# Adaptive-norm encoder block with dilated and neighbourhood attention and feed-forward

A Trainium2 kernel in Tile, and a series of changes to it. Each change is traced through the code, then its result is given.

The start phase loads two 512-column halves of `xT`, normalises them with column sums taken on `pe`, and modulates them with `am1` and `ada` into high and low `h` tiles. The `ada` columns come from streamed `w_ada` chunks held in the `wada` tag. Projections multiply high and low parts in three terms into PSUM; the two attention branches, the gates and a feed-forward part that combines block products follow, with intermediate results parked in DRAM scratch. Tile supplies the semaphores and hands out the slots of each tag, and `tc.manual_schedule` fixes the code order on the engines it names.

## The inputs

The reference program's inputs, by name, type and shape:

~~~text
x: float32 [1, 1024, 1024]
c: float32 [1, 1024]
w_ada: float32 [1, 1024, 6144]
b_ada: float32 [1, 6144]
g_mix: float32 [1, 1024]
w_in: float32 [1, 1024, 5120]
rel_bias: float32 [32, 8]
na_rpb: float32 [1, 8, 15, 31]
w_branch_dil: float32 [1, 512, 1024]
w_branch_na: float32 [1, 512, 1024]
w_out: float32 [1, 1024, 1024]
g_ffn: float32 [1, 1024]
w_up: float32 [1, 1024, 5632]
conv_w: float32 [1, 3, 5632]
conv_b: float32 [1, 5632]
w_down: float32 [1, 2816, 1024]
g_final: float32 [1024]
~~~

## The kernel

This version passes the check below. Parts that the changes do not touch are left out, as marked.

~~~python
import contextlib
import math
import numpy as np
import concourse.bass as bass
from concourse import mybir
FT = mybir.dt.float32
FR = mybir.dt.float32r
AF = mybir.ActivationFunctionType
OP = mybir.AluOpType
PSUM = bass.MemoryType.PSUM
DRAM = bass.MemoryType.DRAM
S = 1024
D = 1024
KT = 8
FF = 22
EPS = 1e-6
NEG = -1e30
BIG = 3.0e38
G = 3
NA_T0 = (0, 2, 6, 10)
NA_NC = (6, 8, 8, 6)
N_PE = 1
def hybrid_encoder(tc, xT, c, w_ada, small, w_in, p1_bias, p23_bias, na_bias, ln2_mult, ident, w_br, w_out,
                   w_up, w_down, out):
    nc = tc.nc
    act, dve, pool, pe, sp = nc.scalar, nc.vector, nc.gpsimd, nc.tensor, nc.sync
    const = tc.alloc_tile_pool(name="const", bufs=1)
    wpool = tc.alloc_tile_pool(name="w", bufs=2)
    dram = tc.alloc_tile_pool(name="scr", bufs=1, space=DRAM)
    def f(ap):
        return ap.bitcast(FT)
    idt = const.tile([128, 128], FT, name="idt")
    sp.dma_start(idt, ident)
    sm = const.tile([128, 248], FT, name="sm")
    cs = const.tile([128, KT], FT, name="cs")
    sp.dma_start(cs, c)
    ones = const.tile([128, 1], FT, name="ones")
    dve.memset(ones, 1.0)
    ada = const.tile([128, 48], FT, name="ada")
    am1 = const.tile([128, KT], FT, name="am1")
    am2 = const.tile([128, KT], FT, name="am2")
    b_ada, g_mix, g_ffn, g_fin = sm[:, 0:48], sm[:, 48:56], sm[:, 56:64], sm[:, 64:72]
    conv = sm[:, 72:248].rearrange("p (j m) -> p j m", j=4)
    def split(raw, hi, lo, lo_eng):
        act.activation(hi, raw, AF.Copy)
        lo_eng.tensor_tensor(lo, raw, f(hi), OP.subtract)
    def w_load(src):
        raw = wpool.tile([128, KT, 128], FT, name="wraw")
        sp.dma_start(raw, src)
        return raw
    def w_split(raw, lo_eng):
        hi = wpool.tile([128, KT, 128], FR, name="whi")
        lo = wpool.tile([128, KT, 128], FR, name="wlo")
        split(raw, hi, lo, lo_eng)
        return hi, lo
    def weights(src, lo_eng):
        return w_split(w_load(src), lo_eng)
    def product(psum, w, moving, k0=0, n=KT):
        whi, wlo = w
        for k in range(n):
            mhi, mlo = moving(k)
            pe.matmul(psum, whi[:, k0 + k], mhi, start=k == 0, stop=False)
            pe.matmul(psum, whi[:, k0 + k], mlo, start=False, stop=False)
            pe.matmul(psum, wlo[:, k0 + k], mhi, start=False, stop=k == n - 1)
    halves = [slice(0, 512), slice(512, 1024)]
    hpool = tc.alloc_tile_pool(name="h", bufs=1, side="right")
    h = {}
    ps_g = tc.alloc_tile_pool(name="psg", bufs=2, space=PSUM)
    qkpool = tc.alloc_tile_pool(name="qk", bufs=3)
    def add_sums(pcol, sq, first):
        for t in range(4):
            pe.matmul(pcol[:, t:t + 1], sq[:, t * 128:(t + 1) * 128], ones, start=first and t == 0, stop=not first and t == 3,
                      skip_group_check=True)
    def rstd_of(pcol, n):
        r = wpool.tile([128, KT], FT, name="rs", bufs=2)
        dve.tensor_scalar(r[:, :n], pcol[:, :n], 1.0 / D, EPS, OP.mult, OP.add)
        act.activation(r[:, :n], r[:, :n], AF.Sqrt)
        dve.reciprocal(r[:, :n], r[:, :n])
        return r
    def bcast(r, psum_pool, tag, n=4):
        pb = psum_pool.tile([128, 512], FT, name="pbc", tag=tag)
        for t in range(n):
            pe.transpose(pb[:, t * 128:(t + 1) * 128], r[:, t:t + 1].to_broadcast([128, 128]), idt)
        return pb
    def h_tile(dtype=FR):
        return hpool.tile([128, 512], dtype, name="h", bufs=32)
    def ada_load(j):
        wt = []
        for t in range(KT):
            wt.append(work.tile([128, 512], FT, name="wada", bufs=12))
            sp.dma_start(wt[t], w_ada[j][:, t])
        return wt
    def ada_chunk(j, wt, n_pe):
        acc = work.tile([128, 512], FT, name="adacc", bufs=2)
        dve.tensor_scalar(acc, wt[n_pe], cs[:, n_pe:n_pe + 1], None, OP.mult)
        for t in range(n_pe + 1, KT):
            dve.scalar_tensor_tensor(acc, wt[t], cs[:, t:t + 1], acc, OP.mult, OP.add)
        parts = [(wt[t], cs[:, t:t + 1]) for t in range(n_pe)] + [(acc, ones)]
        pa = ps_s.tile([128, 4], FT, name="pada", bufs=1)
        for i, (w, col) in enumerate(parts):
            for m in range(4):
                pe.matmul(pa[:, m:m + 1], w[:, m * 128:(m + 1) * 128], col, start=i + m == 0,
                          stop=i == len(parts) - 1 and m == 3, skip_group_check=True)
        dve.tensor_tensor(ada[:, 4 * j:4 * j + 4], pa, b_ada[:, 4 * j:4 * j + 4], OP.add)
    def x_load(hf):
        x = []
        for k in range(KT):
            x.append(work.tile([128, 512], FT, name="xl", bufs=1) if hf + k == KT else h_tile(FT))
            sp.dma_start(x[k], xT[k][:, halves[hf]])
        return x
    def normalise(x, eng):
        accs = [work.tile([128, 512], FT, name="sq", bufs=2) for _ in range(2)]
        for k in range(KT):
            acc = accs[k // 4]
            sq = work.tile([128, 512], FT, name="mt", bufs=4) if k % 4 else acc
            act.activation(sq, x[k], AF.Square)
            if k % 4:
                eng[k // 4].tensor_tensor(acc, acc, sq, OP.add)
        pcol = ps_s.tile([128, KT], FT, name="pcol")
        add_sums(pcol, accs[0], True)
        add_sums(pcol, accs[1], False)
        pb = bcast(rstd_of(pcol, 4), ps_s, "pbc")
        bc = work.tile([128, 512], FT, name="mt", bufs=4)
        if pool in eng[2:]:
            act.activation(bc, pb, AF.Copy)
        for k in range(KT):
            e = eng[2 + k % 2]
            e.tensor_tensor(x[k], x[k], pb if e is dve else bc, OP.mult)
    def modulate(x, hf, ks, lo_eng):
        for k in ks:
            a, b = am1[:, k:k + 1], ada[:, k:k + 1]
            hi, lo = h[hf, k] = h_tile(), h_tile()
            act.activation(hi, x[k], AF.Identity, bias=b, scale=a)
            t = work.tile([128, 512], FT, name="mt", bufs=4)
            dve.tensor_scalar(t, x[k], a, b, OP.mult, OP.add)
            lo_eng[k % 2].tensor_tensor(lo, t, f(hi), OP.subtract)
    def v_load(br, hv):
        return [w_load(w_in[(8, 20)[br] + 2 * hv + t]) for t in range(2)]
    def v_split(raws):
        hi = work.tile([128, KT, 256], FR, name="vwh")
        lo = work.tile([128, KT, 256], FR, name="vwl")
        for t in range(2):
            cc = slice(t * 128, t * 128 + 128)
            split(raws[t], hi[:, :, cc], lo[:, :, cc], pool)
        return hi, lo
    work = tc.alloc_tile_pool(name="start", bufs=2, reuse_waits="tile")
    ps_s = tc.alloc_tile_pool(name="psst", bufs=1, space=PSUM, reuse_waits="tile")
    sig = work.tile([128, KT], FT, name="sig", bufs=1)
    act.activation(sig, cs, AF.Sigmoid)
    dve.tensor_tensor(cs, cs, sig, OP.mult)
    def am1_part(j):
        ks = slice(4 * j, 4 * j + 4)
        dve.scalar_tensor_tensor(am1[:, ks], ada[:, 8 + 4 * j:12 + 4 * j], 1.0, g_mix[:, ks], OP.add, OP.mult)
    with tc.manual_schedule(engines={sp.engine}):
        x = [x_load(0)]
        sp.dma_start(sm, small)
        normalise(x[0], (dve, dve, dve, pool))
        ada_w = {j: ada_load(j) for j in (2, 0)}
        qk_raw = [w_load(w_in[0]), w_load(w_in[4])]
        ada_chunk(2, ada_w[2], N_PE)
        ada_chunk(0, ada_w[0], N_PE)
        qk_w = [w_split(r, pool) for r in qk_raw]
        ada_w = {j: ada_load(j) for j in (3, 1)}
        x.append(x_load(1))
        am1_part(0)
        modulate(x[0], 0, range(4), (dve, pool))
        ada_chunk(3, ada_w[3], N_PE)
        ada_chunk(1, ada_w[1], N_PE)
        am1_part(1)
        modulate(x[0], 0, range(4, 8), (dve, pool))
        v_w = v_split(v_load(0, 0))
        normalise(x[1], (dve, pool, dve, pool))
        modulate(x[1], 1, range(8), (dve, pool))
        ada_w = {j: ada_load(j) for j in (4, 5)}
    def qk_tiles(br, pr, ws=None):
        qt, kt = ((0, 4), (12, 16))[br]
        qs = [qkpool.tile([128, S], FR, name="qs") for _ in range(2)]
        ks = [qkpool.tile([128, S], FR, name="ks") for _ in range(2)]
        kl = qkpool.tile([128, S], FR, name="kl", bufs=2)
        w = ws[0] if ws else weights(w_in[qt + pr], pool)
        for hf, cols in enumerate(halves):
            p = ps_g.tile([128, 512], FT, name="pj")
            product(p, w, lambda k: h[hf, k])
            for i in range(2):
                a, b = slice(64 * i, 64 * i + 64), slice(64 - 64 * i, 128 - 64 * i)
                if br == 0:
                    parts = [(qs[i][:, cols], p)]
                else:
                    qv = qs[i].rearrange("p (c w r t) -> p r w c t", c=4, w=16, r=4)
                    pv = p.rearrange("p (r w c t) -> p r w c t", r=2, w=16, c=4)
                    parts = [(qv[:, cols.start // 256 + r], pv[:, r]) for r in range(2)]
                for d, pp in parts:
                    act.activation(d[a], pp[a], AF.Copy)
                    dve.tensor_tensor(d[b], pp[a], f(d[a]), OP.subtract)
        qb = []
        if br == 0:
            for i in range(2):
                q = qkpool.tile([128, S], FR, name="qb", bufs=2)
                for r in range(4):
                    pool.tensor_scalar(q.rearrange("p (b r j) -> p r b j", b=8, r=4)[:, r],
                                       f(qs[i][:, 256 * r:256 * r + 256]).rearrange("p (b j) -> p b j", b=8), 1.0, None,
                                       OP.mult)
                qb.append(q)
        w = ws[1] if ws else weights(w_in[kt + pr], pool)
        for hf, cols in enumerate(halves):
            p = ps_g.tile([128, 512], FT, name="pj")
            product(p, w, lambda k: h[hf, k])
            for i in range(2):
                a, b = slice(64 * i, 64 * i + 64), slice(64 - 64 * i, 128 - 64 * i)
                act.activation(ks[i][a, cols], p[a], AF.Copy, scale=0.125)
                act.activation(ks[i][b, cols], p[a], AF.Copy, scale=0.125)
                dve.scalar_tensor_tensor(kl[a, cols], p[a], 0.125, f(ks[i][a, cols]), OP.mult, OP.subtract)
        return qs, ks, kl, qb
    va_s = dram.tile([S, 512], FT, name="vas")
    va_b = dram.tile([9, 128, 512], FT, name="vab")
    vb_c = dram.tile([S, 512], FT, name="vbc")
    vb_s = [dram.tile([64 * n, 512], FT, name=f"vb{cb}") for cb, n in enumerate(NA_NC)]
    g_scr = dram.tile([16, 128, S], FT, name="gs")
    o_scr = [dram.tile([4, 128, S], FT, name=n) for n in ("oa", "ob")]
    def va_load(head, work):
        cc = slice(64 * head, 64 * head + 64)
        vr = work.tile([128, 17, 64], FT, name="vr", bufs=1)
        sp.dma_start(vr[:, 0:8], va_s.rearrange("(t p) n -> p t n", p=128)[:, :, cc])
        sp.dma_start(vr[:, 8:15], va_b[1:8].rearrange("j p n -> p j n")[:, :, cc])
        for x_, j in ((15, 0), (16, 8)):
            sp.dma_start(vr[0:64, x_], va_b[j, 0:64, cc])
        return vr
    def va_chunks(cc):
        v4 = va_s.rearrange("(r t) n -> r t n", r=4)[:, :, cc]
        for r in range(4):
            sp.dma_start(va_b[1:8, 32 * r:32 * r + 32, cc], v4[r, 16:240].rearrange("(j p) n -> j p n", p=32))
        for j, t0 in ((0, 0), (8, 240)):
            sp.dma_start(va_b[j, 0:64, cc].rearrange("(r p) n -> r p n", r=4), v4[:, t0:t0 + 16])
    def vb_load(head, work):
        cc = slice(64 * head, 64 * head + 64)
        vr = work.tile([128, 17, 64], FT, name="vr", bufs=1)
        for cb in range(4):
            n = NA_NC[cb]
            sp.dma_start(vr[:16 * n, 4 * cb:4 * cb + 4], vb_s[cb].rearrange("(g p) n -> p g n", g=4)[:, :, cc])
        return vr
    def vb_chunks(cc):
        for cb in range(4):
            t0, n = NA_T0[cb], NA_NC[cb]
            for r in range(4):
                sp.dma_start(vb_s[cb].rearrange("(w r t) n -> r w t n", r=4, t=n)[r, :, :, cc],
                             vb_c[256 * r:256 * r + 256, cc].rearrange("(w t) n -> w t n", t=16)[:, t0:t0 + n])
    qk = qk_tiles(0, 0, qk_w)
    for br in range(2):
        for hv in range(2):
            hi, lo = v_w if br + hv == 0 else v_split(v_load(br, hv))
            for st in range(8):
                p = ps_s.tile([128, 256], FT, name="pv", bufs=3)
                sc = slice(st % 4 * 128, st % 4 * 128 + 128)
                for k in range(KT):
                    hhi, hlo = (t[:, sc] for t in h[st // 4, k])
                    pe.matmul(p, hhi, hi[:, k], start=k == 0, stop=False)
                    pe.matmul(p, hhi, lo[:, k], start=False, stop=False)
                    pe.matmul(p, hlo, hi[:, k], start=False, stop=k == KT - 1)
                vs = work.tile([128, 256], FT, name="vs", bufs=3)
                act.activation(vs, p, AF.Copy)
                sp.dma_start((va_s, vb_c)[br][st * 128:st * 128 + 128, hv * 256:hv * 256 + 256], vs)
            (va_chunks, vb_chunks)[br](slice(hv * 256, hv * 256 + 256))
            for j in range(2):
                jj = 4 + 4 * br + 2 * hv + j
                ada_chunk(jj, ada_w[jj] if jj < 6 else ada_load(jj), 0)
    dve.scalar_tensor_tensor(am2, ada[:, 32:40], 1.0, g_ffn, OP.add, OP.mult)
    work.release()
    ps_s.release()
    ps_a = tc.alloc_tile_pool(name="psa", bufs=2, space=PSUM, reuse_waits="tile")
    def finish_o(po, dst):
        act.activation(dst, po[64:128], AF.Copy)
        dve.tensor_tensor(dst, po[0:64], dst, OP.add)
    def block_chunks(b):
        lo, hi = 32 * b - 16, 32 * b + 16
        if b == 0:
            return ((16, 48), (0, 16)), 192, 192
        if b == 7:
            return ((240, 256), (208, 240)), 0, 192
        return ((lo, hi), (hi, hi + 32)), 64, 256
    def attend_dil(pr, qk, work):
        qs, ks, kl, qb = qk
        u = [work.tile([128, S], FT, name=n) for n in ("u1", "u23")]
        st = work.tile([128, 2, 4, 8], FT, name="st")
        for i in range(2):
            head = 2 * pr + i
            a = slice(64 * i, 64 * i + 64)
            k4 = ks[i].rearrange("p (r t) -> p r t", r=4)
            l4 = kl.rearrange("p (r t) -> p r t", r=4)
            bt = work.tile([128, 768], FT, name="bias", bufs=2)
            sp.dma_start(bt[:, 0:384], p1_bias[head])
            sp.dma_start(bt[:, 384:768], p23_bias[head])
            pool.tensor_tensor(bt[:, 384:768], bt[:, 384:768], lnm, OP.add)
            vr = va_load(head, work)
            vv = work.tile([128, 17, 128], FR, name="vv")
            for m, cs_ in ((128, slice(0, 15)), (64, slice(15, 17))):
                act.activation(vv[:m, cs_, 0:64], vr[:m, cs_], AF.Copy)
                pool.tensor_tensor(vv[:m, cs_, 64:128], vr[:m, cs_], f(vv[:m, cs_, 0:64]), OP.subtract)
            def softmax(d, bias, pp, mi, li):
                dve.tensor_tensor_reduce(pp, d, bias, -1.0, BIG, OP.add, OP.min, mi)
                act.activation(pp, pp, AF.Exp, bias=mi, scale=-1.0, accum_out=li)
            def split_t(pt, m=128, c0=0, c1=512, tt=None):
                th, tl = tt or (work.tile([128, 512], FR, name="th", bufs=3), work.tile([128, 512], FR, name="tl", bufs=3))
                act.activation(th[:m, c0:c1], pt[:m, c0:c1], AF.Copy)
                dve.tensor_tensor(tl[:m, c0:c1], pt[:m, c0:c1], f(th[:m, c0:c1]), OP.subtract)
                return th, tl
            for r in range(4):
                s = ps_a.tile([128, 512], FT, name="S")
                P = work.tile([128, 2, 256], FT, name="P", bufs=5)
                for g in range(2):
                    d = s[:, 256 * g:256 * g + 256]
                    qc = slice(256 * r + 128 * g, 256 * r + 128 * g + 128)
                    kc = slice(256 * r, 256 * r + 256)
                    pe.matmul(d, qs[i][:, qc], ks[i][:, kc], start=True, stop=False)
                    pe.matmul(d, qs[i][a, qc], kl[a, kc], start=False, stop=True)
                    e = 2 * r + g
                    softmax(d, bt[:, 512 - 128 * g:768 - 128 * g], P[:, g], st[:, i, 2, e:e + 1], st[:, i, 3, e:e + 1])
                pt = ps_a.tile([128, 512], FT, name="T")
                for kc in range(2):
                    for g in range(2):
                        pe.transpose(pt[:, 256 * kc + 128 * g:256 * kc + 128 * g + 128],
                                     P[:, g, 128 * kc:128 * kc + 128], idt)
                tt = split_t(pt)
                if r % 2 == 0:
                    po = ps_a.tile([128, 512], FT, name="O")
                for kc in range(2):
                    for x_, t in enumerate(tt):
                        pe.matmul(po[:, 256 * (r % 2):256 * (r % 2) + 256], vv[:, 2 * r + kc],
                                  t[:, 256 * kc:256 * kc + 256], start=kc == 0 and x_ == 0, stop=kc == 1 and x_ == 1)
                if r % 2:
                    dst = u[1][a, 256 * r - 256:256 * r + 256]
                    finish_o(po, dst)
            at = {}
            po = [None, None]
            for n, bs in enumerate(((0, 7), (1, 2), (3, 4), (5, 6))):
                s = ps_a.tile([128, 512], FT, name="S")
                P = work.tile([128, 2, 256], FT, name="P", bufs=5)
                for x_, b in enumerate(bs):
                    chunks, off, w = block_chunks(b)
                    d = s[:, 256 * x_:256 * x_ + w]
                    qc = slice(128 * b, 128 * b + 128)
                    c0 = 0
                    for t0, t1 in chunks:
                        dd = d[:, c0:c0 + 4 * (t1 - t0)]
                        pe.matmul(dd, qb[i][:, qc], k4[:, :, t0:t1], start=True, stop=False)
                        pe.matmul(dd, qb[i][a, qc], l4[a, :, t0:t1], start=False, stop=True)
                        c0 += 4 * (t1 - t0)
                    softmax(d, bt[:, off:off + w], P[:, x_, :w], st[:, i, 0, b:b + 1], st[:, i, 1, b:b + 1])
                    at[b] = P[:, x_]
                if n == 0:
                    continue
                grp = ((0, 8, 1), (2, 3), (4, 5), (6, 7))[n - 1] if n < 3 else (4, 5, 6, 7)
                for js in ([grp] if n < 3 else [(4, 5), (6, 7)]):
                    pt = ps_a.tile([128, 512], FT, name="T")
                    c0, where = 0, {}
                    for j in js:
                        where[j] = c0
                        for b in (j - 1, j):
                            if 0 <= b < 8:
                                m = 64 if j in (0, 8) else 128
                                o = {(0, 0): 128, (0, 1): 0, (7, 7): 64, (7, 8): 0}.get((b, j), 128 * (j - b))
                                pe.transpose(pt[:m, c0:c0 + 128], at[b][:, o:o + m], idt)
                                c0 += 128
                    if js[0] == 0:
                        tt = split_t(pt, 64, 0, 256)
                        split_t(pt, 128, 256, 512, tt)
                    else:
                        tt = split_t(pt)
                    for j in js:
                        m, ch = (64, 15 + j // 8) if j in (0, 8) else (128, 7 + j)
                        own_b = [b for b in (j - 1, j) if 0 <= b < 8]
                        parts = [own_b] if own_b[0] // 4 == own_b[-1] // 4 else [[own_b[0]], [own_b[1]]]
                        for part in parts:
                            z = part[0] // 4
                            fresh = po[z] is None
                            if fresh:
                                po[z] = ps_a.tile([128, 512], FT, name="O")
                            c0 = where[j] + 128 * (part[0] - own_b[0])
                            w = 128 * len(part)
                            for x_, t in enumerate(tt):
                                pe.matmul(po[z][:, 128 * (part[0] % 4):128 * (part[0] % 4) + w], vv[:m, ch],
                                          t[:m, c0:c0 + w], start=fresh and x_ == 0, stop=False,
                                          skip_group_check=True)
            for z in range(2):
                dst = u[0][a, 512 * z:512 * z + 512]
                finish_o(po[z], dst)
        xs = work.tile([128, 2, 2, 8], FT, name="xs")
# ... lines 387 to 389 left out
        fa = work.tile([128, 2, 2, 8], FT, name="fa")
        fb = work.tile([128, 2, 2, 8], FT, name="fb")
        fl = work.tile([128, 2, 8], FT, name="fl")
# ... lines 393 to 395 left out
        act.activation(fa, fa, AF.Exp)
        dve.tensor_tensor(fb[:, 0], fa[:, 0], st[:, :, 1], OP.mult)
        dve.tensor_tensor(fb[:, 1], fa[:, 1], xs[:, :, 1], OP.mult)
        dve.tensor_tensor(fl, fb[:, 0], fb[:, 1], OP.add)
        dve.reciprocal(fl, fl)
        for g in range(2):
            dve.tensor_tensor(fa[:, g], fa[:, g], fl, OP.mult)
        fx = work.tile([128, 2, 8], FT, name="fx")
        for r in range(4):
            for q in range(4):
                dve.tensor_copy(fx[32 * q:32 * q + 32, :, 2 * r:2 * r + 2], fa[32 * r:32 * r + 32, 1, :, q:8:4])
        for g, fac in ((0, fa[:, 0]), (1, fx)):
            for z in range(2):
                fw = work.tile([128, 4, 2, 64], FT, name="P", bufs=5)
                act.activation(fw, fac[:, :, 4 * z:4 * z + 4].rearrange("p i b -> p b i")
                               .rearrange("p b (i o) -> p b i o", o=1).to_broadcast([128, 4, 2, 64]), AF.Copy)
                pt = ps_a.tile([128, 512], FT, name="T")
                for b in range(4):
                    pe.transpose(pt[:, 128 * b:128 * b + 128], fw[:, b], idt)
                dst = u[g][:, 512 * z:512 * z + 512]
                dve.tensor_tensor(dst, dst, pt, OP.mult)
        for z in range(2):
            dst = u[1].rearrange("p (r b j) -> p b r j", r=4, b=8)[:, 4 * z:4 * z + 4]
            src = u[0][:, 512 * z:512 * z + 512].rearrange("p (b r j) -> p b r j", b=4, r=4)
            pool.tensor_tensor(dst, dst, src, OP.add)
        sp.dma_start(o_scr[0][pr], u[1])
    def attend_na(pr, qk, work):
        qs, ks, kl, qb = qk
        oT = work.tile([128, S], FT, name="u1")
        for i in range(2):
            head = 2 * pr + i
            a = slice(64 * i, 64 * i + 64)
            kv, lv = (t.rearrange("p (r w t) -> p w r t", r=4, w=16) for t in (ks[i], kl))
            st = work.tile([128, 2, 8], FT, name="stb")
            vr = vb_load(head, work)
            vv = work.tile([128, 17, 128], FR, name="vv")
            for m, c0, c1 in ((96, 0, 4), (128, 4, 12), (96, 12, 16)):
                act.activation(vv[:m, c0:c1, 0:64], vr[:m, c0:c1], AF.Copy)
                pool.tensor_tensor(vv[:m, c0:c1, 64:128], vr[:m, c0:c1], f(vv[:m, c0:c1, 0:64]), OP.subtract)
            col = 0
            pn = {}
            for cb in range(4):
                t0, n = NA_T0[cb], NA_NC[cb]
                kn = 48 * n
                bt = work.tile([128, 768], FT, name="bias", bufs=2)
                sp.dma_start(bt[:, :2 * kn], na_bias[head][:, col:col + 2 * kn])
                P = work.tile([128, 2, 384], FT, name="P", bufs=5)
                for R in range(2):
                    s = ps_a.tile([128, 512], FT, name="S")
                    d = s[:, :kn]
                    qc = slice(256 * cb + 128 * R, 256 * cb + 128 * R + 128)
                    ki = (slice(4 * R, 4 * R + 12), slice(None), slice(t0, t0 + n))
                    pe.matmul(d, qs[i][:, qc], kv[(slice(None), *ki)], start=True, stop=False)
                    pe.matmul(d, qs[i][a, qc], lv[(a, *ki)], start=False, stop=True)
                    e = 2 * cb + R
                    pp = P[:, R, :kn]
                    dve.tensor_tensor_reduce(pp, d, bt[:, kn * R:kn * R + kn], -1.0, BIG, OP.add, OP.min,
                                             st[:, 0, e:e + 1])
                    act.activation(pp, pp, AF.Exp, bias=st[:, 0, e:e + 1], scale=-1.0, accum_out=st[:, 1, e:e + 1])
# ... lines 455 to 460 left out
            for pair in ((0, 3), (1, 2)):
# ... lines 462 to 465 left out
                for sp4 in spots:
                    pt = ps_a.tile([128, 512], FT, name="T")
                    for x_, (cb, g, R) in enumerate(sp4):
                        pe.transpose(pt[:m, 128 * x_:128 * x_ + 128], pn[cb][:, R, m * (g - R):m * (g - R) + m], idt)
                    th = work.tile([128, 512], FR, name="th", bufs=3)
                    tl = work.tile([128, 512], FR, name="tl", bufs=3)
# ... lines 472 to 474 left out
                po = ps_a.tile([128, 512], FT, name="O")
# ... lines 476 to 489 left out
    def gate_tile(t, work):
        w = weights(w_in[24 + t], pool)
        for hf, cols in enumerate(halves):
            p = ps_g.tile([128, 512], FT, name="pj")
            product(p, w, lambda k: h[hf, k])
            g = work.tile([128, 512], FT, name="gs")
            act.activation(g, p, AF.Copy)
            sp.dma_start(g_scr[t][:, cols], g)
    with tc.tile_pool(name="at", bufs=2, reuse_waits="tile") as work:
        lnm = work.tile([128, 384], FT, name="lnm", bufs=1)
# ... lines 500 to 510 left out
    ps = tc.alloc_tile_pool(name="ps", bufs=1, space=PSUM, reuse_waits="tile")
    mxpool = tc.alloc_tile_pool(name="mx", bufs=1, side="right", reuse_waits="tile")
    def half_tile(dtype=FT):
        return mxpool.tile([128, 512], dtype, name="x2", bufs=16)
    def load_x(src, hf, m):
        x = half_tile()
        sp.dma_start(x, src[m][:, halves[hf]])
        return x
    x2 = [[load_x(xT, hf, m) for m in range(KT)] for hf in range(2)]
    mpool = tc.alloc_tile_pool(name="mg", bufs=1, side="right", reuse_waits="tile")
    ms = [mpool.tile([128, KT, S], FR, name=n) for n in ("mhi", "mlo")]
    def o_operands(br, tp):
        o = [tp.tile([128, 4, S], FR, name=f"o{br}{n}") for n in ("hi", "lo")]
        for hf in range(2):
            for pr in range(4):
                raw = opool.tile([128, 512], FT, name="oraw", bufs=4)
                sp.dma_start(raw, o_scr[br][pr][:, halves[hf]])
                split(raw, o[0][:, pr, halves[hf]], o[1][:, pr, halves[hf]], dve)
        return o
    opool = tc.alloc_tile_pool(name="o", bufs=1, reuse_waits="tile")
    o = [o_operands(0, opool)]
    with tc.tile_pool(name="gate", bufs=1, reuse_waits="tile") as work:
        o.append(o_operands(1, work))
        for m in range(KT):
            w = weights(w_br[m], pool)
            for hf in range(2):
                sg = []
                for br in range(2):
                    g = work.tile([128, 512], FT, name="g", bufs=4)
                    sp.dma_start(g, g_scr[8 * br + m][:, halves[hf]])
                    act.activation(g, g, AF.Sigmoid)
                    p = ps.tile([128, 512], FT, name="pj", bufs=6)
# ... lines 543 to 548 left out
    def operand(t, hi, lo, lo_eng):
        act.activation(hi, t, AF.Copy)
        lo_eng.tensor_tensor(lo, t, f(hi), OP.subtract)
    STEPS = (("11", "B11"), ("S2", "T2"), ("S1", "T1"), ("S3", "T3"), ("12", "B21"), ("S4", "B22"), ("22", "T4"))
    names = tuple(b for _, b in STEPS)
    def a_operands(raw, n, work, st):
# ... lines 555 to 557 left out
        def pair(src, names, hi, lo):
            split(src, hi, lo, pool)
            for i, name in enumerate(names):
                st[name] = (hi[:, i], lo[:, i])
# ... lines 562 to 564 left out
        hi, lo = (wpool.tile([128, KT, 128], FR, name=t).rearrange("p (a b) m -> p a b m", a=2)[:, :, :n]
# ... lines 566 to 568 left out
        hi, lo = (work.tile([128, 2, n, 128], FR, name=t, bufs=3) for t in ("wsh", "wsl"))
# ... lines 570 to 572 left out
        hi, lo = (work.tile([128, 2, n, 128], FR, name=t, bufs=3) for t in ("wsh", "wsl"))
# ... lines 574 to 578 left out
    def products(st, n, moving, done, seq=range(7)):
        p, c = {}, {}
        def bank(x_):
            p[x_] = ps.tile([128, 512], FT, name="pj", bufs=6)
            return p[x_]
        def tmp(x_):
            c[x_] = wide()
            return c[x_]
# ... lines 587 to 616 left out
    def reserve(tile_pool, tags):
        for name, size, bufs in tags:
            tile_pool.tile([128, size // 4], FT, name=name, bufs=bufs)
    keep = tc.alloc_tile_pool(name="keep", bufs=1, reuse_waits="tile")
    reserve(keep, (("wc", 2048, 5), ("big", 4096, 9)))
    def wide(dtype=FT):
        return keep.tile([128, 512], dtype, name="wc", bufs=5)
    def big(shape, dtype=FT):
        return keep.tile(shape, dtype, name="big", bufs=9)
    movs = {g0: {} for g0 in range(0, 9, G)}
    rest = (9, 10, 20, 21)
    def moved(n, src):
        hi, lo = ((work2 if n in ("B11", "T2", "T1", "T3") else work1).tile(
            [128, 512], FR, name=n + e, bufs=G) for e in "hl")
        operand(src, hi, lo, dve)
        return hi, lo
    def a_load(i):
        ra = big([128, S])
        sp.dma_start(ra, a_scr[i])
        return ra
# ... lines 637 to 656 left out
    def end_operands(ends):
        ra = [a_load(i) for i in rest]
        yield
        yield
        spots = [(hf, i) for hf in range(2) for i in range(4)]
        for j in range(7):
            for x_, (hf, i) in enumerate(spots):
                if x_ // G == j:
                    ends[hf, i] = moved(names[j], ra[i][:, halves[hf]])
            yield
    def acc(m, hf, src):
        xx = x3[m, hf]
        dve.scalar_tensor_tensor(xx, src, ada[:, 40 + m:41 + m], xx, OP.mult, OP.add)
    jobs = [(g0, q) for g0 in range(0, 9, G) for q in range(4)]
    def down_load(g0, q):
        raw = []
        for i in range(2):
            r = wpool.tile([128, KT, 128], FT, name="wraw").rearrange("p (a b) m -> p a b m", a=2)[:, :, :G]
            sp.dma_start(r, w_down[q + 4 * i].rearrange("p (a b) m -> p a b m", a=2)[:, :, g0:g0 + G])
            raw.append(r)
        return raw
    oppool = tc.alloc_tile_pool(name="ops", bufs=1, reuse_waits="tile")
    ops = {n: [oppool.tile([128, 4, 512], FR, name=n + e) for e in ("hi", "lo")] for n in ("B21", "B11")}
    x_scr = dram.tile([KT, 128, S], FT, name="xs")
    a_scr = dram.tile([FF, 128, S], FT, name="as")
# ... lines 682 to 684 left out
    def shifted(src, b, hi, lo):
        act.activation(hi, src, AF.Identity, bias=b)
        dve.scalar_tensor_tensor(lo, src, b, f(hi), OP.add, OP.subtract)
    def out_tile(hf, m, sqa, scaled):
        cols = halves[hf]
        w = weights(w_out[m], dve)
        p = ps.tile([128, 512], FT, name="pj", bufs=6)
# ... lines 692 to 701 left out
    def up_load(t):
        raw = []
        for i in range(2):
            r = big([128, KT, 128]) if t % 2 else wpool.tile([128, KT, 128], FT, name="wraw")
            sp.dma_start(r, w_up[t + FF * i])
            raw.append(r.rearrange("p (a b) m -> p a b m", a=2))
        return raw
# ... lines 709 to 713 left out
    pcol = ps.tile([128, KT], FT, name="pcol")
# ... lines 715 to 732 left out
    oppool2 = tc.alloc_tile_pool(name="ops2", bufs=1, side="right", reuse_waits="tile")
    for n in ("T2", "T1", "T3"):
        ops[n] = [oppool2.tile([128, 4, 512], FR, name=n + e) for e in ("hi", "lo")]
    late = {n: [] for n in ("B22", "T4")}
    with tc.tile_pool(name="up", bufs=2, reuse_waits="tile") as work:
        def conv_in(y, t, hf, src):
            act.activation(y[:, halves[hf]], src, AF.Identity, bias=conv[:, 3, t:t + 1], scale=conv[:, 1, t:t + 1])
        def conv_taps(y, t, ph):
            w0, w2 = conv[:, 0, t:t + 1], conv[:, 2, t:t + 1]
            def tap(dst, src, wt):
                dve.scalar_tensor_tensor(y[:, dst], src, wt, y[:, dst], OP.mult, OP.add)
            tap(slice(256, 768), ph[0], w0)
            tap(slice(768, 1024), ph[1][:, 0:256], w0)
            tap(slice(1, 256), ph[1][:, 256:511], w0)
            tap(slice(0, 256), ph[0][:, 256:512], w2)
            tap(slice(256, 768), ph[1], w2)
            tap(slice(768, 1023), ph[0][:, 1:256], w2)
# ... lines 750 to 775 left out
        def advance(g):
            for j in g:
                if j >= 0:
                    return j
        pcol = ps.tile([128, KT], FT, name="pcol")
# ... lines 781 to 790 left out
        def t_scale(k):
            for i in (k, 4 + k):
                dve.tensor_tensor(m2[i], m2[i], bc, OP.mult)
        def t_diffs(k):
            dve.tensor_tensor(m1[k], m2[k], m1[k], OP.subtract)
            dve.tensor_tensor(t2[k], m2[4 + k], m1[k], OP.subtract)
        def t_split(n, k, src, b):
            shifted(src, b, ops[n][0][:, k], ops[n][1][:, k])
# ... lines 799 to 820 left out
        for t in range(FF):
# ... lines 822 to 829 left out
            for j in gens[t] if t < 2 else up_products(t, sts[t]):
# ... lines 831 to 837 left out
                if t == FF - 1 and j == 3:
                    oppool2.release()
                    work2 = tc.alloc_tile_pool(name="down2", bufs=1, side="right", reuse_waits="tile")
# ... lines 841 to 849 left out
    work1 = tc.alloc_tile_pool(name="down", bufs=1, reuse_waits="tile")
# ... lines 851 to 869 left out
    for hf in range(2):
        cols = halves[hf]
        for m in range(KT):
            raw = wpool.tile([128, KT, 128], FT, name="wraw")
            sp.dma_start(raw[:, :4].rearrange("p (a b) m -> p a b m", a=2),
                         w_down[m].rearrange("p (a b) m -> p a b m", a=2)[:, :, 9:11])
            whi = wpool.tile([128, KT, 128], FR, name="whi")
            wlo = wpool.tile([128, KT, 128], FR, name="wlo")
            split(raw[:, :4], whi[:, :4], wlo[:, :4], dve)
            p = ps.tile([128, 512], FT, name="pj", bufs=6)
# ... lines 880 to 891 left out
        pcol = ps.tile([128, KT], FT, name="pcol")
# ... lines 893 to 901 left out
_POS = np.array([4 * t + r for r in range(4) for t in range(256)])
def _bucket(rel):
    n, exact = 16, 8
    a = np.abs(rel)
    af = np.maximum(a, 1).astype(np.float32)
    large = exact + (np.log(af / np.float32(exact)) / np.float32(math.log(1024 / exact))
                     * np.float32(n - exact)).astype(np.int32)
    large = np.minimum(large, n - 1)
    return np.where(rel > 0, n, 0) + np.where(a < exact, a, large)
def _p1_index():
    p = np.arange(128)[:, None]
    def window(u0, u1):
        r, u = np.divmod(np.arange(4 * (u1 - u0)), u1 - u0)
        rel = 4 * (u0 + u - 16 - p % 32) + r - p // 32
        return np.where(np.abs(rel) <= 64, _bucket(rel), 32)
    return np.concatenate([window(32, 48), window(0, 32), window(32, 64), window(16, 32)], axis=1)
def _p23_index():
    p, u = np.arange(128)[:, None], np.arange(384)[None, :]
    dt = u - 128 - p
    near, far = np.abs(dt) <= 64, dt % 4 == 0
    return np.where(near | far, _bucket(4 * dt), 32), np.where(near & far, math.log(2.0), 0.0).astype(np.float32)
# ... lines 923 to 936 left out
def _rows(w):
    k, n = w.shape[0] // 128, w.shape[1] // 128
    return w.reshape(k, 128, n, 128).transpose(2, 1, 0, 3)
def _cols(v):
    return v.reshape(-1, 128).T
# ... lines 942 to 964 left out
def kernel(**inputs):
# ... lines 966 to 971 left out
    args = {k: nc.dram_tensor(k, v.shape, mybir.dt.from_np(v.dtype), kind="ExternalInput").ap()
            for k, v in arrays.items()}
    out = nc.dram_tensor("out", (KT, 128, S), FT, kind="ExternalOutput").ap()
# ... lines 975 to 982 left out
~~~

## The check

Each version is built for the chip and then run in the instruction-level simulator with its race detector on. The run must end, and the outputs must be finite and agree with the reference within bounds. A version can fail by a data race (a PSUM bank conflict among them), a semaphore race, a deadlock, NaN or inf, wrong values, a read of memory that it has not written, or a refusal by the build. The simulator fills memory that was never written with NaN and refuses most reads of bytes that still belong to an earlier tile. Tile gives a tile its slot at its first write; tiles of one tag take their slots in the order in which the code first writes them, while other ready work may be reordered; a deadlock over slots is found when the kernel is built.

## Change 1, to the kernel above

~~~diff
--- before.py
+++ after.py
@@ -338,12 +338,17 @@
                     chunks, off, w = block_chunks(b)
                     d = s[:, 256 * x_:256 * x_ + w]
                     qc = slice(128 * b, 128 * b + 128)
-                    c0 = 0
-                    for t0, t1 in chunks:
-                        dd = d[:, c0:c0 + 4 * (t1 - t0)]
-                        pe.matmul(dd, qb[i][:, qc], k4[:, :, t0:t1], start=True, stop=False)
-                        pe.matmul(dd, qb[i][a, qc], l4[a, :, t0:t1], start=False, stop=True)
-                        c0 += 4 * (t1 - t0)
+                    if w == 256:
+                        (t0, _), (_, t1) = chunks
+                        keys = [(d, slice(t0, t1), 32)]
+                    else:
+                        keys = [(d[:, c:c + 4 * (t1 - t0)], slice(t0, t1), t1 - t0)
+                                for c, (t0, t1) in zip((0, 4 * (chunks[0][1] - chunks[0][0])), chunks)]
+                    for dd, ts, t in keys:
+                        pe.matmul(dd, qb[i][:, qc], k4[:, :, ts].rearrange("p r (c t) -> p c r t", t=t), start=True,
+                                  stop=False)
+                        pe.matmul(dd, qb[i][a, qc], l4[a, :, ts].rearrange("p r (c t) -> p c r t", t=t), start=False,
+                                  stop=True)
                     softmax(d, bt[:, off:off + w], P[:, x_, :w], st[:, i, 0, b:b + 1], st[:, i, 1, b:b + 1])
                     at[b] = P[:, x_]
                 if n == 0:
~~~

The change issues one pair of score matmuls over both key chunks of an inner block where it issued two pairs, reading the keys through a rearranged view. Two things are to be checked: whether the "p c r t" view gives the columns of `d` the key order that `bt` and the later transposes expect, and whether `keys` gives blocks 0 and 7 their former chunk offsets and widths.

`k4` views the keys as `"p (r t) -> p r t"`, four residues of 256 steps. For b = 1 to 6 the chunks are (32b-16, 32b+16) and (32b+16, 32b+48), so `slice(t0, t1)` spans 64 adjacent steps. With t=32 the view walks c, then r, then t: columns 0-127 hold the first chunk residue by residue, and columns 128-255 hold the second. From column 64, which is `off`, `_p1_index` lays out `window(0, 32), window(32, 64)`, each residue-major. The transposes start at `128 * (j - b)`, that is 0 or 128. All three orders agree, and 256 columns stay inside one bank.

Block 0 has chunks (16, 48) and (0, 16). `zip` gives offset 0 with width 128, then 4 * 32 = 128 with width 64. Block 7 has (240, 256) and (208, 240), which gives offset 0 with width 64, then 64 with width 128. In both, t equals the chunk's length, so c has one value and the order stays r, t. The table `{(0, 0): 128, (0, 1): 0, (7, 7): 64, (7, 8): 0}` reads exactly these offsets.

Verdict: it passes the check.

Result: the version passed the check.

## Change 2, on top of change 1

~~~diff
--- before.py
+++ after.py
@@ -19,7 +19,6 @@
 G = 3
 NA_T0 = (0, 2, 6, 10)
 NA_NC = (6, 8, 8, 6)
-N_PE = 1
 def hybrid_encoder(tc, xT, c, w_ada, small, w_in, p1_bias, p23_bias, na_bias, ln2_mult, ident, w_br, w_out,
                    w_up, w_down, out):
     nc = tc.nc
@@ -87,28 +86,40 @@
     def ada_load(j):
         wt = []
         for t in range(KT):
-            wt.append(work.tile([128, 512], FT, name="wada", bufs=12))
+            wt.append(work.tile([128, 512], FT, name="wada", bufs=14))
             sp.dma_start(wt[t], w_ada[j][:, t])
         return wt
-    def ada_chunk(j, wt, n_pe):
-        acc = work.tile([128, 512], FT, name="adacc", bufs=2)
-        dve.tensor_scalar(acc, wt[n_pe], cs[:, n_pe:n_pe + 1], None, OP.mult)
-        for t in range(n_pe + 1, KT):
-            dve.scalar_tensor_tensor(acc, wt[t], cs[:, t:t + 1], acc, OP.mult, OP.add)
-        parts = [(wt[t], cs[:, t:t + 1]) for t in range(n_pe)] + [(acc, ones)]
+    def ada_sums(j, parts):
         pa = ps_s.tile([128, 4], FT, name="pada", bufs=1)
         for i, (w, col) in enumerate(parts):
             for m in range(4):
                 pe.matmul(pa[:, m:m + 1], w[:, m * 128:(m + 1) * 128], col, start=i + m == 0,
                           stop=i == len(parts) - 1 and m == 3, skip_group_check=True)
         dve.tensor_tensor(ada[:, 4 * j:4 * j + 4], pa, b_ada[:, 4 * j:4 * j + 4], OP.add)
+    def ada_rows(wt, ts, acc=None):
+        for t in ts:
+            if acc is None:
+                acc = wt[t]
+                dve.tensor_scalar(acc, acc, cs[:, t:t + 1], None, OP.mult)
+            else:
+                dve.scalar_tensor_tensor(acc, wt[t], cs[:, t:t + 1], acc, OP.mult, OP.add)
+    def ada_rows_pool(wt):
+        for t in range(3):
+            act.activation(wt[t], wt[t], AF.Copy, scale=cs[:, t:t + 1])
+            if t:
+                pool.tensor_tensor(wt[0], wt[0], wt[t], OP.add)
+    def ada_join(wt):
+        dve.tensor_tensor(wt[3], wt[3], wt[0], OP.add)
+    def ada_chunk(j, wt):
+        ada_rows(wt, range(KT))
+        ada_sums(j, [(wt[0], ones)])
     def x_load(hf):
         x = []
         for k in range(KT):
             x.append(work.tile([128, 512], FT, name="xl", bufs=1) if hf + k == KT else h_tile(FT))
             sp.dma_start(x[k], xT[k][:, halves[hf]])
         return x
-    def normalise(x, eng):
+    def squares(x, eng):
         accs = [work.tile([128, 512], FT, name="sq", bufs=2) for _ in range(2)]
         for k in range(KT):
             acc = accs[k // 4]
@@ -119,12 +130,14 @@
         pcol = ps_s.tile([128, KT], FT, name="pcol")
         add_sums(pcol, accs[0], True)
         add_sums(pcol, accs[1], False)
+        return pcol
+    def norm_bcast(pcol):
         pb = bcast(rstd_of(pcol, 4), ps_s, "pbc")
         bc = work.tile([128, 512], FT, name="mt", bufs=4)
-        if pool in eng[2:]:
-            act.activation(bc, pb, AF.Copy)
-        for k in range(KT):
-            e = eng[2 + k % 2]
+        act.activation(bc, pb, AF.Copy)
+        return pb, bc
+    def scale_x(x, pb, bc, ks, e):
+        for k in ks:
             e.tensor_tensor(x[k], x[k], pb if e is dve else bc, OP.mult)
     def modulate(x, hf, ks, lo_eng):
         for k in ks:
@@ -151,27 +164,49 @@
     def am1_part(j):
         ks = slice(4 * j, 4 * j + 4)
         dve.scalar_tensor_tensor(am1[:, ks], ada[:, 8 + 4 * j:12 + 4 * j], 1.0, g_mix[:, ks], OP.add, OP.mult)
-    with tc.manual_schedule(engines={sp.engine}):
+    with tc.manual_schedule(engines={e.engine for e in (sp, act, dve, pool, pe)}):
         x = [x_load(0)]
         sp.dma_start(sm, small)
-        normalise(x[0], (dve, dve, dve, pool))
         ada_w = {j: ada_load(j) for j in (2, 0)}
         qk_raw = [w_load(w_in[0]), w_load(w_in[4])]
-        ada_chunk(2, ada_w[2], N_PE)
-        ada_chunk(0, ada_w[0], N_PE)
-        qk_w = [w_split(r, pool) for r in qk_raw]
-        ada_w = {j: ada_load(j) for j in (3, 1)}
+        ada_w.update({j: ada_load(j) for j in (3, 1)})
+        v_raw = v_load(0, 0)
         x.append(x_load(1))
+        pcol = squares(x[0], (dve, dve))
+        ada_rows_pool(ada_w[2])
+        ada_rows(ada_w[2], (3, 4))
+        pb, bc = norm_bcast(pcol)
+        ada_rows(ada_w[2], (5, 6), ada_w[2][3])
+        ada_join(ada_w[2])
+        ada_rows_pool(ada_w[0])
+        scale_x(x[0], pb, bc, range(4), dve)
+        scale_x(x[0], pb, bc, range(4, 8), pool)
+        ada_rows(ada_w[0], range(3, 7))
+        ada_sums(2, [(ada_w[2][3], ones), (ada_w[2][7], cs[:, 7:8])])
         am1_part(0)
-        modulate(x[0], 0, range(4), (dve, pool))
-        ada_chunk(3, ada_w[3], N_PE)
-        ada_chunk(1, ada_w[1], N_PE)
+        ada_join(ada_w[0])
+        ada_rows(ada_w[0], (7,), ada_w[0][3])
+        qk_w = [w_split(r, e) for r, e in zip(qk_raw, (dve, pool))]
+        ada_sums(0, [(ada_w[0][3], ones)])
+        modulate(x[0], 0, range(0, 2), (dve, pool))
+        ada_rows_pool(ada_w[3])
+        ada_rows(ada_w[3], (3, 4))
+        modulate(x[0], 0, range(2, 4), (dve, pool))
+        ada_rows(ada_w[3], (5, 6), ada_w[3][3])
+        ada_join(ada_w[3])
+        ada_rows_pool(ada_w[1])
+        ada_rows(ada_w[1], range(3, 7))
+        ada_sums(3, [(ada_w[3][3], ones), (ada_w[3][7], cs[:, 7:8])])
         am1_part(1)
+        ada_join(ada_w[1])
+        ada_sums(1, [(ada_w[1][3], ones), (ada_w[1][7], cs[:, 7:8])])
         modulate(x[0], 0, range(4, 8), (dve, pool))
-        v_w = v_split(v_load(0, 0))
-        normalise(x[1], (dve, pool, dve, pool))
-        modulate(x[1], 1, range(8), (dve, pool))
-        ada_w = {j: ada_load(j) for j in (4, 5)}
+    v_w = v_split(v_raw)
+    pb, bc = norm_bcast(squares(x[1], (dve, pool)))
+    scale_x(x[1], pb, bc, range(0, 8, 2), dve)
+    scale_x(x[1], pb, bc, range(1, 8, 2), pool)
+    modulate(x[1], 1, range(8), (dve, pool))
+    ada_w = {j: ada_load(j) for j in (4, 5)}
     def qk_tiles(br, pr, ws=None):
         qt, kt = ((0, 4), (12, 16))[br]
         qs = [qkpool.tile([128, S], FR, name="qs") for _ in range(2)]
@@ -262,7 +297,7 @@
             (va_chunks, vb_chunks)[br](slice(hv * 256, hv * 256 + 256))
             for j in range(2):
                 jj = 4 + 4 * br + 2 * hv + j
-                ada_chunk(jj, ada_w[jj] if jj < 6 else ada_load(jj), 0)
+                ada_chunk(jj, ada_w[jj] if jj < 6 else ada_load(jj))
     dve.scalar_tensor_tensor(am2, ada[:, 32:40], 1.0, g_ffn, OP.add, OP.mult)
     work.release()
     ps_s.release()
~~~

The change spreads the ada sums over four engines, orders the start phase up to the second half's compute by hand on all five, and loads `v_raw` and `x_load(1)` before its compute. Two things are to be checked: whether the `wada` slots that `sp` needs ahead of `x_load(1)` come free without work behind the first `h` tiles of `modulate`, and whether all eight rows of each chunk enter `ada_sums` exactly once.

`sp` issues, in code order, the loads of chunks 2 and 0, `qk_raw`, chunks 3 and 1, `v_raw`, then `x_load(1)`. Tag `wada` has 14 slots for these 32 tiles. All 16 tiles of chunks 2 and 0 come back through work up to `ada_sums(0, [(ada_w[0][3], ones)])`, above the first `modulate`. Chunk 3's eight and chunk 1's first six then fill all 14 slots, and the load of `ada_w[1][6]` waits.

The first readers of chunk 3 are `ada_rows_pool(ada_w[3])` and `ada_rows(ada_w[3], (3, 4))`. On `act` and `dve`, both ordered by hand, they stand behind `modulate(x[0], 0, range(0, 2), (dve, pool))`. Its `hi` is a new `h` tile. First writes of tag `h` keep code order, so it must follow the seven `h` tiles of `x_load(1)`, although 32 slots are ample. Those DMAs stand on `sp` behind `ada_w[1][6]`. The circle closes and the build finds a deadlock.

The rows themselves are sound: 0-2, 3-6 and 7 of every chunk reach `ada_sums` once each.

Verdict: it deadlocks.

Result: the version deadlocked.

~~~text
DeadlockException: Deadlock detected!
Tile wada_174 (needed by I-175, InstDMACopy from kernel.py::90) is waiting for a slot of tag 'wada' (without tag= or offset=, a tile's tag is its name) of pool 'start' (bufs=14); all of that tag's slots are held by wada_146, wada_148, wada_150, wada_152, wada_154, wada_156, wada_158, wada_160, wada_162, wada_164, wada_166, wada_168, wada_170, wada_172.
If the tiles on a line above must be live at the same time, raise bufs= for their tag or give some of them another tag.
  line 1015, in kernel: with tile.TileContext(nc, schedule_with_timeline_sim=True) as tc:
~~~

## Change 3, on top of change 1

~~~diff
--- before.py
+++ after.py
@@ -19,7 +19,6 @@
 G = 3
 NA_T0 = (0, 2, 6, 10)
 NA_NC = (6, 8, 8, 6)
-N_PE = 1
 def hybrid_encoder(tc, xT, c, w_ada, small, w_in, p1_bias, p23_bias, na_bias, ln2_mult, ident, w_br, w_out,
                    w_up, w_down, out):
     nc = tc.nc
@@ -87,28 +86,40 @@
     def ada_load(j):
         wt = []
         for t in range(KT):
-            wt.append(work.tile([128, 512], FT, name="wada", bufs=12))
+            wt.append(work.tile([128, 512], FT, name="wada", bufs=14))
             sp.dma_start(wt[t], w_ada[j][:, t])
         return wt
-    def ada_chunk(j, wt, n_pe):
-        acc = work.tile([128, 512], FT, name="adacc", bufs=2)
-        dve.tensor_scalar(acc, wt[n_pe], cs[:, n_pe:n_pe + 1], None, OP.mult)
-        for t in range(n_pe + 1, KT):
-            dve.scalar_tensor_tensor(acc, wt[t], cs[:, t:t + 1], acc, OP.mult, OP.add)
-        parts = [(wt[t], cs[:, t:t + 1]) for t in range(n_pe)] + [(acc, ones)]
+    def ada_sums(j, parts):
         pa = ps_s.tile([128, 4], FT, name="pada", bufs=1)
         for i, (w, col) in enumerate(parts):
             for m in range(4):
                 pe.matmul(pa[:, m:m + 1], w[:, m * 128:(m + 1) * 128], col, start=i + m == 0,
                           stop=i == len(parts) - 1 and m == 3, skip_group_check=True)
         dve.tensor_tensor(ada[:, 4 * j:4 * j + 4], pa, b_ada[:, 4 * j:4 * j + 4], OP.add)
+    def ada_rows(wt, ts, acc=None):
+        for t in ts:
+            if acc is None:
+                acc = wt[t]
+                dve.tensor_scalar(acc, acc, cs[:, t:t + 1], None, OP.mult)
+            else:
+                dve.scalar_tensor_tensor(acc, wt[t], cs[:, t:t + 1], acc, OP.mult, OP.add)
+    def ada_rows_pool(wt):
+        for t in range(3):
+            act.activation(wt[t], wt[t], AF.Copy, scale=cs[:, t:t + 1])
+            if t:
+                pool.tensor_tensor(wt[0], wt[0], wt[t], OP.add)
+    def ada_join(wt):
+        dve.tensor_tensor(wt[3], wt[3], wt[0], OP.add)
+    def ada_chunk(j, wt):
+        ada_rows(wt, range(KT))
+        ada_sums(j, [(wt[0], ones)])
     def x_load(hf):
         x = []
         for k in range(KT):
             x.append(work.tile([128, 512], FT, name="xl", bufs=1) if hf + k == KT else h_tile(FT))
             sp.dma_start(x[k], xT[k][:, halves[hf]])
         return x
-    def normalise(x, eng):
+    def squares(x, eng):
         accs = [work.tile([128, 512], FT, name="sq", bufs=2) for _ in range(2)]
         for k in range(KT):
             acc = accs[k // 4]
@@ -119,12 +130,14 @@
         pcol = ps_s.tile([128, KT], FT, name="pcol")
         add_sums(pcol, accs[0], True)
         add_sums(pcol, accs[1], False)
+        return pcol
+    def norm_bcast(pcol):
         pb = bcast(rstd_of(pcol, 4), ps_s, "pbc")
         bc = work.tile([128, 512], FT, name="mt", bufs=4)
-        if pool in eng[2:]:
-            act.activation(bc, pb, AF.Copy)
-        for k in range(KT):
-            e = eng[2 + k % 2]
+        act.activation(bc, pb, AF.Copy)
+        return pb, bc
+    def scale_x(x, pb, bc, ks, e):
+        for k in ks:
             e.tensor_tensor(x[k], x[k], pb if e is dve else bc, OP.mult)
     def modulate(x, hf, ks, lo_eng):
         for k in ks:
@@ -151,27 +164,49 @@
     def am1_part(j):
         ks = slice(4 * j, 4 * j + 4)
         dve.scalar_tensor_tensor(am1[:, ks], ada[:, 8 + 4 * j:12 + 4 * j], 1.0, g_mix[:, ks], OP.add, OP.mult)
-    with tc.manual_schedule(engines={sp.engine}):
+    with tc.manual_schedule(engines={e.engine for e in (sp, act, dve, pool, pe)}):
         x = [x_load(0)]
         sp.dma_start(sm, small)
-        normalise(x[0], (dve, dve, dve, pool))
         ada_w = {j: ada_load(j) for j in (2, 0)}
         qk_raw = [w_load(w_in[0]), w_load(w_in[4])]
-        ada_chunk(2, ada_w[2], N_PE)
-        ada_chunk(0, ada_w[0], N_PE)
-        qk_w = [w_split(r, pool) for r in qk_raw]
-        ada_w = {j: ada_load(j) for j in (3, 1)}
+        ada_w.update({j: ada_load(j) for j in (3, 1)})
+        pcol = squares(x[0], (dve, dve))
+        ada_rows_pool(ada_w[2])
+        ada_rows(ada_w[2], (3, 4))
+        pb, bc = norm_bcast(pcol)
+        ada_rows(ada_w[2], (5, 6), ada_w[2][3])
+        ada_join(ada_w[2])
+        ada_rows_pool(ada_w[0])
+        scale_x(x[0], pb, bc, range(4), dve)
+        scale_x(x[0], pb, bc, range(4, 8), pool)
+        ada_rows(ada_w[0], range(3, 7))
+        ada_sums(2, [(ada_w[2][3], ones), (ada_w[2][7], cs[:, 7:8])])
+        am1_part(0)
+        ada_join(ada_w[0])
+        ada_rows(ada_w[0], (7,), ada_w[0][3])
+        qk_w = [w_split(r, e) for r, e in zip(qk_raw, (dve, pool))]
+        ada_sums(0, [(ada_w[0][3], ones)])
+        modulate(x[0], 0, range(0, 2), (dve, pool))
+        ada_rows_pool(ada_w[3])
+        ada_rows(ada_w[3], (3, 4))
+        modulate(x[0], 0, range(2, 4), (dve, pool))
+        ada_rows(ada_w[3], (5, 6), ada_w[3][3])
+        ada_join(ada_w[3])
+        ada_rows_pool(ada_w[1])
+        ada_rows(ada_w[1], range(3, 7))
+        ada_sums(3, [(ada_w[3][3], ones), (ada_w[3][7], cs[:, 7:8])])
+        am1_part(1)
+        ada_join(ada_w[1])
+        ada_sums(1, [(ada_w[1][3], ones), (ada_w[1][7], cs[:, 7:8])])
+        modulate(x[0], 0, range(4, 8), (dve, pool))
+        v_raw = v_load(0, 0)
         x.append(x_load(1))
-        am1_part(0)
-        modulate(x[0], 0, range(4), (dve, pool))
-        ada_chunk(3, ada_w[3], N_PE)
-        ada_chunk(1, ada_w[1], N_PE)
-        am1_part(1)
-        modulate(x[0], 0, range(4, 8), (dve, pool))
-        v_w = v_split(v_load(0, 0))
-        normalise(x[1], (dve, pool, dve, pool))
-        modulate(x[1], 1, range(8), (dve, pool))
-        ada_w = {j: ada_load(j) for j in (4, 5)}
+    v_w = v_split(v_raw)
+    pb, bc = norm_bcast(squares(x[1], (dve, pool)))
+    scale_x(x[1], pb, bc, range(0, 8, 2), dve)
+    scale_x(x[1], pb, bc, range(1, 8, 2), pool)
+    modulate(x[1], 1, range(8), (dve, pool))
+    ada_w = {j: ada_load(j) for j in (4, 5)}
     def qk_tiles(br, pr, ws=None):
         qt, kt = ((0, 4), (12, 16))[br]
         qs = [qkpool.tile([128, S], FR, name="qs") for _ in range(2)]
@@ -262,7 +297,7 @@
             (va_chunks, vb_chunks)[br](slice(hv * 256, hv * 256 + 256))
             for j in range(2):
                 jj = 4 + 4 * br + 2 * hv + j
-                ada_chunk(jj, ada_w[jj] if jj < 6 else ada_load(jj), 0)
+                ada_chunk(jj, ada_w[jj] if jj < 6 else ada_load(jj))
     dve.scalar_tensor_tensor(am2, ada[:, 32:40], 1.0, g_ffn, OP.add, OP.mult)
     work.release()
     ps_s.release()
~~~

The change spreads the ada sums over four engines, orders the start phase up to the second half's compute by hand on all five, and places `v_load` and `x_load(1)` after `modulate(x[0], ...)`. Two things are to be checked: whether every `wada` slot that a load on `sp` waits for is released by work not waiting on that load, and whether all eight rows of each chunk enter `ada_sums` exactly once.

`sp` loads chunks 2, 0, 3 and 1 through 14 `wada` slots. Chunk 2 and six rows of chunk 0 fill them, and `ada_w[0][6]` waits. Work through `ada_join(ada_w[2])` touches no chunk but 2 and frees its rows 0, 1, 2, 4, 5 and 6; `ada_sums(2, ...)` frees 3 and 7. Chunk 0 is returned by `ada_sums(0, ...)`. Chunk 3 and six rows of chunk 1 then hold all slots, and `ada_w[1][6]` and `ada_w[1][7]` take slots that the work through `ada_join(ada_w[3])` frees.

Between these stand the modulations of k = 0 to 3. Their `h` tiles follow only the eight of `x[0]`, because `x_load(1)` is written below them: 8 + 8 = 16 of 32 slots, with no wait on `sp`. After 16 modulated tiles, `x_load(1)` reaches 8 + 16 + 7 = 31. The last two rows of chunk 5 wait on `ada_chunk` of chunk 4, which reads no other chunk.

In chunks 2, 3 and 1, rows 0-2 gather in `wt[0]`, rows 3-6 in `wt[3]`, `ada_join` merges them, and row 7 enters with `cs[:, 7:8]`. Chunk 0 adds row 7 to `wt[3]` instead. Each row counts once.

Verdict: it passes the check.

Result: the version passed the check.

## Change 4, on top of change 3

~~~diff
--- before.py
+++ after.py
@@ -179,34 +179,30 @@
         ada_rows_pool(ada_w[0])
         scale_x(x[0], pb, bc, range(4), dve)
         scale_x(x[0], pb, bc, range(4, 8), pool)
-        ada_rows(ada_w[0], range(3, 7))
         ada_sums(2, [(ada_w[2][3], ones), (ada_w[2][7], cs[:, 7:8])])
         am1_part(0)
+        ada_rows(ada_w[0], range(3, 7))
         ada_join(ada_w[0])
         ada_rows(ada_w[0], (7,), ada_w[0][3])
+        ada_sums(0, [(ada_w[0][3], ones)])
         qk_w = [w_split(r, e) for r, e in zip(qk_raw, (dve, pool))]
-        ada_sums(0, [(ada_w[0][3], ones)])
-        modulate(x[0], 0, range(0, 2), (dve, pool))
-        ada_rows_pool(ada_w[3])
-        ada_rows(ada_w[3], (3, 4))
-        modulate(x[0], 0, range(2, 4), (dve, pool))
-        ada_rows(ada_w[3], (5, 6), ada_w[3][3])
-        ada_join(ada_w[3])
-        ada_rows_pool(ada_w[1])
-        ada_rows(ada_w[1], range(3, 7))
-        ada_sums(3, [(ada_w[3][3], ones), (ada_w[3][7], cs[:, 7:8])])
+        modulate(x[0], 0, range(4), (dve, dve))
+        for j in (3, 1):
+            ada_rows_pool(ada_w[j])
+            ada_rows(ada_w[j], range(3, 7))
+            ada_join(ada_w[j])
+            ada_sums(j, [(ada_w[j][3], ones), (ada_w[j][7], cs[:, 7:8])])
         am1_part(1)
-        ada_join(ada_w[1])
-        ada_sums(1, [(ada_w[1][3], ones), (ada_w[1][7], cs[:, 7:8])])
         modulate(x[0], 0, range(4, 8), (dve, pool))
+    with tc.manual_schedule(engines={sp.engine}):
         v_raw = v_load(0, 0)
         x.append(x_load(1))
-    v_w = v_split(v_raw)
-    pb, bc = norm_bcast(squares(x[1], (dve, pool)))
-    scale_x(x[1], pb, bc, range(0, 8, 2), dve)
-    scale_x(x[1], pb, bc, range(1, 8, 2), pool)
-    modulate(x[1], 1, range(8), (dve, pool))
-    ada_w = {j: ada_load(j) for j in (4, 5)}
+        v_w = v_split(v_raw)
+        pb, bc = norm_bcast(squares(x[1], (dve, pool)))
+        scale_x(x[1], pb, bc, range(0, 8, 2), dve)
+        scale_x(x[1], pb, bc, range(1, 8, 2), pool)
+        modulate(x[1], 1, range(8), (dve, pool))
+        ada_w = {j: ada_load(j) for j in (4, 5)}
     def qk_tiles(br, pr, ws=None):
         qt, kt = ((0, 4), (12, 16))[br]
         qs = [qkpool.tile([128, S], FR, name="qs") for _ in range(2)]
~~~

The change reorders the hand-scheduled ada sums and modulation, and puts the second half's loads and compute in a block where only `sp` is ordered by hand. Two things are to be checked: whether the last `wada` loads of `ada_load(5)` get slots from an `ada_chunk(4)` that can run while `sp` waits, and whether each `modulate` call follows the `ada` and `am1` columns it reads.

`ada_load(4)` and `ada_load(5)` end the second block, where `engines={sp.engine}` orders `sp` alone. The first block's `ada_sums` calls have consumed chunks 3 and 1, so 14 slots take chunk 4 and six rows of chunk 5; `ada_w[5][6]` waits. `ada_chunk(jj, ada_w[jj] if jj < 6 else ada_load(jj))` with jj = 4 reads chunk 4, `cs`, `ones` and `b_ada` on `dve` and `pe`, which may take it while `sp` waits. Its `pada` bank was freed by chunk 1's final add, and no store queued later on `sp` is among its inputs. Its eight tiles come back and both loads proceed.

The first block still finishes chunk 2 before it needs `ada_w[0][6]`, and chunk 3 before it needs `ada_w[1][6]`, so the loads there get slots too. In it `ada_sums(2, ...)` writes `ada` columns 8-11, `am1_part(0)` turns them into `am1` columns 0-3, and `ada_sums(0, ...)` writes `ada` columns 0-3. `modulate(x[0], 0, range(4), (dve, dve))` stands below all three. The loop `for j in (3, 1):` writes `ada` columns 12-15 and 4-7, `am1_part(1)` makes `am1` columns 4-7, and `range(4, 8)` follows. `modulate(x[1], 1, range(8), (dve, pool))` comes later still, so each call finds its columns written.

Verdict: it passes the check.

Result: the version passed the check.
